# A change to a kernel

A Trainium2 kernel in raw Bass for eight cores. Each change is traced through the code before it is run; then its result is given, and at the end why.

## The inputs

From the reference program:

~~~python
D_MODEL = 1024
BATCH = 2
SEQ = 8192
DEPTH = 2
D_MIX = D_MODEL
HEAD_DIM = 64
N_HEADS = 8
N_KV_HEADS = 2
Q_PER_KV = N_HEADS // N_KV_HEADS
D_ATTN = N_HEADS * HEAD_DIM
D_KV = N_KV_HEADS * HEAD_DIM
WINDOW = 128
BLOCK = 128
N_GM_GROUPS = 8
GM_GROUP_DIM = 64
D_GM = N_GM_GROUPS * GM_GROUP_DIM
CHUNK = 128
D_IN = D_ATTN + 2 * D_KV + D_ATTN + 3 * D_GM
EPS = 1e-6
NEG_INF = -1e30
def setup_inputs(seed: int = 0) -> dict:
    key = jax.random.key(seed)
    ks = jax.random.split(key, 12)
    f32 = jnp.float32
    x = jax.random.normal(ks[0], (BATCH, SEQ, D_MODEL), f32)
    c = jax.random.normal(ks[1], (BATCH, D_MODEL), f32)
    w_ada = jax.random.normal(ks[2], (DEPTH, D_MODEL, 3 * D_MODEL), f32) * D_MODEL ** -0.5
    b_ada = jax.random.normal(ks[3], (DEPTH, 3 * D_MODEL), f32) * 0.02
    norm_gain = 1.0 + 0.01 * jax.random.normal(ks[4], (DEPTH, D_MODEL), f32)
    w_in = jax.random.normal(ks[5], (DEPTH, D_MODEL, D_IN), f32) * D_MODEL ** -0.5
    q_gain = 1.0 + 0.01 * jax.random.normal(ks[6], (DEPTH, HEAD_DIM), f32)
    k_gain = 1.0 + 0.01 * jax.random.normal(ks[7], (DEPTH, HEAD_DIM), f32)
    sink = jax.random.normal(ks[8], (DEPTH, N_HEADS), f32) * 0.5
    w_s = jax.random.normal(ks[9], (DEPTH, N_GM_GROUPS, CHUNK, CHUNK), f32) * (0.5 * CHUNK ** -0.5)
    b_s = 1.0 + 0.01 * jax.random.normal(ks[10], (DEPTH, N_GM_GROUPS, CHUNK), f32)
    w_out = jax.random.normal(ks[11], (DEPTH, D_MIX, D_MODEL), f32) * D_MIX ** -0.5
    return {"x": x, "c": c, "w_ada": w_ada, "b_ada": b_ada, "norm_gain": norm_gain,
            "w_in": w_in, "q_gain": q_gain, "k_gain": k_gain, "sink": sink,
            "w_s": w_s, "b_s": b_s, "w_out": w_out}
~~~

## The kernel

This version passes the check below. Parts that the changes do not touch are left out, as marked.

~~~python
import contextlib
import numpy as np
import ml_dtypes
import concourse.bass as bass
import concourse.mybir as mybir
from concourse.bass_utils import run_bass_kernel_spmd
F32 = mybir.dt.float32
BF16 = mybir.dt.bfloat16
AF = mybir.ActivationFunctionType
ALU = mybir.AluOpType
AX = mybir.AxisListType
D = 1024
SEQ = 8192
NCORES = 8
DEPTH = 2
# ... lines 16 to 22 left out
SECS = {"ga": (0, 512), "gg": (512, 512), "u": (1024, 512), "kv": (1536, 256), "vg": (1792, 512), "q": (2304, 512)}
class Queue:
# ... lines 25 to 27 left out
    def wait_ge(self, sem, value):
        if self.passed.get(sem, 0) < value:
            self.h.wait_ge(sem, value)
            self.passed[sem] = value
class Unit:
    def __init__(self, u, blocks, before):
        self.u, self.blocks, self.before = u, blocks, before
# ... lines 35 to 37 left out
        self.mixed = blocks[0][0] != blocks[-1][0]
        self.layer = blocks[0][0]
        self.pair = None
# ... lines 41 to 46 left out
def plan():
    lists = [[(0, 0)]] + [[(0, b), (0, b + 1)] for b in range(1, 18, 2)] + [[(0, 19), (1, 1)]]
    lists += [[(1, b), (1, b + 1)] for b in range(2, 17, 2)] + [[(1, 18)]]
    units, pairs = [], []
# ... lines 51 to 57 left out
    for n in units:
# ... lines 59 to 61 left out
    return units, pairs
def _bc_last(ap, n):
    return bass.AP(tensor=ap.tensor, offset=ap.offset, ap=[list(x) for x in ap.ap] + [[0, n]])
def build_program():
# ... lines 66 to 69 left out
    IN = "ExternalInput"
# ... lines 71 to 74 left out
    gate0_d = dram("gate0", [128, 8, D], F32, IN)
    ada1_d = dram("ada1", [128, 12, 8, 256], F32, IN)
    bada_gate_d = dram("bada_gate", [DEPTH, 1, D], F32, IN)
    w_in = {k: dram("w_" + k, [DEPTH, 128, 8, n], F32, IN) for k, (c, n) in SECS.items()}
    wsT_d = dram("wsT", [DEPTH, 128, 8, 128], F32, IN)
    bs_d = dram("bs", [4, DEPTH, 512], F32, IN)
    w_out = dram("w_out", [DEPTH, 128, 8, D], F32, IN)
# ... lines 82 to 84 left out
    def sb(name, shape, dt):
        return es.enter_context(nc.sbuf_tensor("sb_" + name, list(shape), dt))
    def sem(name):
        return es.enter_context(nc.semaphore(name))
# ... lines 89 to 95 left out
    Kz = [sb(f"Kz{kv}", [128, 8 * 128], BF16) for kv in range(2)]
    Vaug = sb("Vaug", [128, 8, 2, 128], BF16)
    Ec = sb("Ec", [128, 6, 512], BF16)
    WsT = sb("WsT", [128, DEPTH, 8, 128], BF16)
    Rb = sb("Rb", [128, DEPTH, 4, 128], BF16)
    gate_bc = sb("gate_bc", [128, DEPTH, D], F32)
    cond_bf = sb("cond_bf", [128, 8], BF16)
    zer = sb("zer", [128, 16], BF16)
    adacol = sb("adacol", [128, DEPTH, 16], F32)
    Gc = sb("Gc", [128, DEPTH, 8], F32)
    kg8 = sb("kg8", [128, DEPTH], F32)
    es_sl = sb("es_sl", [128, DEPTH, 4], F32)
# ... lines 108 to 128 left out
    bada_col = cols[:, 28:60].rearrange("p (l c) -> p l c", l=DEPTH)
    ng_col = cols[:, 60:76].rearrange("p (l c) -> p l c", l=DEPTH)
    qg_col, kg_col = cols[:, 76:78], cols[:, 78:80]
    sink_col = cols[:, 80:88].rearrange("p (l c) -> p l c", l=DEPTH)
    vsq = qsq[0]
    condbc = xh[:].bitcast(BF16)[:, 0:1024].rearrange("p (k n) -> p k n", k=8)
    ps = [es.enter_context(nc.psum_tensor(f"ps{i}", [128, 512], F32)) for i in range(8)]
    stg = gate_bc[:, 0, 0:512].rearrange("p (a b) -> p a b", a=4)
    stg2 = gate_bc[:, 1, 0:512].rearrange("p (a b) -> p a b", a=4)
    units, pairs = plan()
    place = {blk: (n, i) for n in units for i, blk in enumerate(n.blocks)}
# ... lines 140 to 144 left out
    for k in ("ga", "gg", "kv", "q"):
# ... lines 146 to 148 left out
    ada0_st = [WB[:, 2048 * i:2048 * (i + 1)] for i in range(7)] + [hT[2].rearrange("p a b -> p (a b)")]
    gate0_st = WB[:, 0:8192].rearrange("p (k n) -> p k n", k=8)
    ada1_st = [WB[:, 2048 * i:2048 * (i + 1)].rearrange("p (k n) -> p k n", k=8) for i in range(7)]
    d_cols, d_mats, d_tab, d_bs = sem("d_cols"), sem("d_mats"), sem("d_tab"), sem("d_bs")
# ... lines 153 to 159 stand in the diff
    d_w = {k: sem("d_w" + k) for k in SECS}
    d_wo = [sem(f"d_wo{h}") for h in range(2)]
    s_eps, s_stg, s_rbh, s_rbl, s_rb = sem("s_eps"), sem("s_stg"), sem("s_rbh"), sem("s_rbl"), sem("s_rb")
    s_cond, s_condbc, s_es, s_kg8, s_zero, s_zer = (sem("s_" + n) for n in ("cond", "condbc", "es", "kg8", "zero", "zer"))
    s_ada0, s_g0, s_ada1, s_adad, s_gc = (sem("s_" + n) for n in ("ada0", "g0", "ada1", "adad", "gc"))
    s_xsq, s_ml, s_ms, s_xr, s_tr, s_ht = (sem("s_" + n) for n in ("xsq", "ml", "ms", "xr", "tr", "ht"))
    s_pk, s_ksq, s_kss, s_tkl, s_tk, s_kp = (sem("s_" + n) for n in ("pk", "ksq", "kss", "tkl", "tk", "kp"))
    s_vv, s_va, s_vo = sem("s_vv"), sem("s_va"), sem("s_vo")
    s_ga, s_sg, s_gg, s_sgg, s_u, s_ug = (sem("s_" + n) for n in ("ga", "sg", "gg", "sgg", "u", "ug"))
    s_vg, s_vsq, s_vred, s_svl, s_sv, s_vn, s_gm, s_ygm = (
        sem("s_" + n) for n in ("vg", "vsq", "vred", "svl", "sv", "vn", "gm", "ygm"))
    s_q, s_qsq, s_qss, s_tql, s_tq, s_qn = (sem("s_" + n) for n in ("q", "qsq", "qss", "tql", "tq", "qn"))
    s_sc, s_pt, s_pv, s_dd, s_rl, s_rd, s_t, s_ya = (
        sem("s_" + n) for n in ("sc", "pt", "pv", "dd", "rl", "rd", "t", "ya"))
    s_out, s_om, s_oa = sem("s_out"), sem("s_om"), sem("s_oa")
    groups = []
    for n in units:
        if n.mixed:
# ... lines 178 to 181 left out
        return {6: [9, 10], 7: [11, 12]}.get(g, [g + 3] if g < 6 else [g + 5] if g < 16 else [])
    def turn_at(g):
        us = {7: [10, 11]}.get(g, [g + 3] if g < 7 else [g + 4] if g < 16 else [])
# ... lines 185 to 191 stand in the diff
    def kslot(n, i):
        return (n.u % 4) * 2 + i
    def keys(p, i, r):
# ... lines 195 to 197 left out
    def nth_x(n):
        return sum(m.xslot == n.xslot for m in units[:n.u + 1])
    def x_buf(n, i):
        if n.xslot is None:
            nth = {(0, 0): 1, (10, 0): 2, (10, 1): 3}[n.u, i]
            return xh, d_xh, 16 * nth
        return xres[n.xslot][i], d_x[n.xslot][i], 16 * nth_x(n)
    def stored(n, i):
        return d_st[n.xslot][i], 16 * sum(m.xslot == n.xslot and m.pair is not None for m in units[:n.u + 1])
# ... lines 207 to 213 stand in the diff
        def bank(i):
            if drained[i]:
                pe.wait_ge(*drained[i])
            return ps[i]
        def ada0():
# ... lines 219 to 229 left out
            drained[0] = (s_adad, 1)
        def gate0():
            pe.wait_ge(s_condbc, 1)
            for hf in range(2):
                bk = (0, 2)[hf]
                pg = bank(bk)
                for kc in range(8):
                    pe.wait_ge(d_gate0[kc // 4], 16)
                    m = nc.tensor.matmul(pg[:], lhsT=condbc[:, kc, :], rhs=gate0_st[:, kc, hf * 512:(hf + 1) * 512],
                                         start=(kc == 0), stop=(kc == 7))
                m.then_inc(s_g0, 1)
                drained[bk] = (s_adad, 2 + hf)
        def ada1(g, k, bk):
# ... lines 243 to 258 left out
            drained[bk] = (s_adad, 4 + pc)
        def turn(n, hf, bk):
            tb = bank(bk).bitcast(BF16)
            for c in range(4):
                for i in range(n.n):
                    pe.wait_ge(s_xr, n.before + i + 1)
                    m = nc.tensor.transpose(tb[:, c * 256 + i * 128:c * 256 + (i + 1) * 128],
                                            xr[i][:, (4 * hf + c) * 128:(4 * hf + c + 1) * 128], identb)
            m.then_inc(s_tr, 1)
            drained[bk] = (s_ht, 2 * n.u + hf + 1)
        def k_proj(n, bk):
            H = hT[n.u % 3]
            pk = bank(bk)
            parts = [(i, i + 1) for i in range(2)] if n.mixed else [(0, n.n)]
            for i0, i1 in parts:
                W = woff[n.blocks[i0][0], "kv"]
                pe.wait_ge(d_w["kv"], 16 * (n.blocks[i0][0] + 1))
# ... lines 276 to 281 left out
        def k_norm(n, bk):
            pe.wait_ge(s_ksq, n.u + 1)
            nc.tensor.matmul(ps[bk][:, 256:256 + n.w], lhsT=BD, rhs=ksq[:, 0:n.w], start=True, stop=True
                             ).then_inc(s_kss, 1)
        def v_proj(n, bk):
            H = hT[n.u % 3]
            pv = bank(bk)
            for i in range(n.n):
                W = woff[n.blocks[i][0], "kv"]
                for kc in range(8):
                    m = nc.tensor.matmul(pv[:, i * 128:(i + 1) * 128], lhsT=H[:, kc, i * 128:(i + 1) * 128],
                                         rhs=W[:, kc, 128:256], start=(kc == 0), stop=(kc == 7))
            m.then_inc(s_vv, 1)
            drained[bk] = (s_va, n.u + 1)
        def project(p, sec, jp, bk, signal, freed):
            H = hT[p.unit.u % 3]
            W = woff[p.l, sec]
            pe.wait_ge(d_w[sec], 16 * (p.l + 1))
# ... lines 300 to 308 left out
        def vgm(p, i, bk):
            H = hT[p.unit.u % 3]
            W = woff[p.l, "vg"]
            pe.wait_ge(d_w["vg"], 16 * (p.l + 1))
            o = bank(bk)
            for kc in range(8):
                m = nc.tensor.matmul(o[:], lhsT=H[:, kc, i * 128:(i + 1) * 128], rhs=W[:, kc, :],
                                     start=(kc == 0), stop=(kc == 7))
            m.then_inc(s_vg, 1)
# ... lines 318 to 324 stand in the diff
            for gr in range(8):
                m = nc.tensor.matmul(o[:, (gr // 2) * 128:(gr // 2 + 1) * 128], lhsT=vnpad[i][:, gr, :],
                                     rhs=WsT[:, p.l, gr, :], start=False, stop=(gr == 7), skip_group_check=True)
            m.then_inc(s_gm, 1)
            drained[bk] = (s_ygm, 2 * p.g + i + 1)
        def q_norm(p, jp, bk):
            qss = bank(bk)
            pe.wait_ge(s_qsq, 2 * p.g + jp + 1)
            nc.tensor.matmul(qss[:], lhsT=BD, rhs=qsq[jp][:], start=True, stop=True).then_inc(s_qss, 1)
            drained[bk] = (s_tql, 2 * p.g + jp + 1)
        def score(p, i, kv, r):
            if p is None:
                return
            t = (i * 2 + kv) * 3 + r
# ... lines 339 to 341 left out
            nc.tensor.matmul(sc[:], lhsT=identb, rhs=Ec[:, kv * 3 + r, :], start=True, stop=False)
            n, j = keys(p, i, r)
            pe.wait_ge(s_kp, n.u + 1)
            pe.wait_ge(s_qn, 2 * p.g + 2)
            nc.tensor.matmul(sc[:], lhsT=Kz[kv][:, kslot(n, j) * 128:(kslot(n, j) + 1) * 128],
                             rhs=QnT[p.g % 2][:, :, i * 128:(i + 1) * 128], start=False, stop=True).then_inc(s_sc, 1)
            drained[bk] = (s_pt, 12 * p.g + t + 1)
        def weigh(p, i, kv):
            if p is None:
                return
            bk = 5 + kv
            o = bank(bk)
            for r in range(3):
# ... lines 355 to 357 left out
                pe.wait_ge(s_pt, 12 * p.g + (i * 2 + kv) * 3 + r + 1)
                m = nc.tensor.matmul(o[:], lhsT=Vaug[:, kslot(n, j), kv, :], rhs=PT[kv * 3 + r][:], start=(r == 0),
# ... lines 360 to 362 left out
        def out(p, i, hf, bk):
# ... lines 364 to 366 left out
            for c in range(8):
# ... lines 368 to 374 left out
                m = nc.tensor.matmul(o[:], lhsT=y, rhs=Wout[:, c, hf * 512:(hf + 1) * 512],
                                     start=(c == 0), stop=(c == 7))
            m.then_inc(s_out, 1)
            drained[bk] = (s_oa, 4 * p.g + 2 * i + hf + 1)
# ... lines 379 to 451 stand in the diff
        turn(units[0], 1, 2)
        turn(units[1], 0, 7)
        turn(units[1], 1, 3)
# ... lines 455 to 460 left out
    def scalar_program():
        ac = Queue(nc.scalar)
        def square(gi):
            k = gi % 2
            if gi >= 2:
                ac.wait_ge(s_ml, gi - 1)
            for j, (n, i) in enumerate(groups[gi]):
                x, s, v = x_buf(n, i)
                ac.wait_ge(s, v)
                ac.wait_ge(s_tr, 2 * n.u)
                nc.scalar.activation(out=xr[i][:], in_=x[:], func=AF.Square, accum_out=ssb[k][:, j:j + 1]
                                     ).then_inc(s_xsq, 1)
        def scale(gi):
# ... lines 474 to 476 left out
            ac.wait_ge(s_xsq, n.before + i + 1)
            ac.wait_ge(s_eps, 1)
            if gi >= 2:
                pn, pi = groups[gi - 2][-1]
                ac.wait_ge(s_xr, pn.before + pi + 1)
            nc.scalar.activation(out=msb[k][:, 0:w], in_=ssb[k][:, 0:w], func=AF.Ln, bias=eps_col[:, 0:1],
                                 scale=1.0 / D).then_inc(s_ml, 1)
            ac.wait_ge(s_ml, gi + 1)
            nc.scalar.activation(out=msb[k][:, 0:w], in_=msb[k][:, 0:w], func=AF.Exp, scale=-0.5).then_inc(s_ms, 1)
        def gate_attn(p, jp, bk):
            ac.wait_ge(s_ga, 2 * p.g + jp + 1)
            if p.g >= 2:
                ac.wait_ge(s_t, 2 * (p.g - 2) + 2)
            nc.scalar.activation(out=sg[p.g % 2][:, 2 * jp:2 * jp + 2, :],
                                 in_=ps[bk].rearrange("p (a b) -> p a b", a=2), func=AF.Silu).then_inc(s_sg, 1)
        def gate_gmlp(p, jp, bk):
            ac.wait_ge(s_gg, 2 * p.g + jp + 1)
            ac.wait_ge(s_ug, 2 * p.g)
            nc.scalar.activation(out=sgg[:, 2 * jp:2 * jp + 2, :], in_=ps[bk].rearrange("p (a b) -> p a b", a=2),
                                 func=AF.Silu).then_inc(s_sgg, 1)
        def k_square(n, bk):
            ac.wait_ge(s_pk, n.u + 1)
            ac.wait_ge(s_kss, n.u)
            nc.scalar.activation(out=ksq[:, 0:n.w], in_=ps[bk][:, 0:n.w], func=AF.Square).then_inc(s_ksq, 1)
        def k_scale(n, bk):
            ac.wait_ge(s_kss, n.u + 1)
            ac.wait_ge(s_kp, n.u)
            nc.scalar.activation(out=tk[:, 0:n.w], in_=ps[bk][:, 256:256 + n.w], func=AF.Ln, bias=eps_col[:, 0:1],
                                 scale=1.0 / 64).then_inc(s_tkl, 1)
            ac.wait_ge(s_tkl, n.u + 1)
            nc.scalar.activation(out=tk[:, 0:n.w], in_=tk[:, 0:n.w], func=AF.Exp, scale=-0.5).then_inc(s_tk, 1)
        def v_square(p, i, bk):
# ... lines 509 to 515 stand in the diff
            ac.wait_ge(s_vred, n)
            nc.scalar.activation(out=ssv[i][:], in_=ssv[i][:], func=AF.Ln, bias=eps_col[:, 0:1],
                                 scale=1.0 / 64).then_inc(s_svl, 1)
            ac.wait_ge(s_svl, n)
            nc.scalar.activation(out=ssv[i][:], in_=ssv[i][:], func=AF.Exp, scale=-0.5).then_inc(s_sv, 1)
# ... lines 521 to 527 stand in the diff
            ac.wait_ge(s_qss, n)
            ac.wait_ge(s_qn, n - 2)
            nc.scalar.activation(out=tq[jp][:], in_=ps[bk][:], func=AF.Ln, bias=eps_col[:, 0:1],
                                 scale=1.0 / 64).then_inc(s_tql, 1)
            ac.wait_ge(s_tql, n)
            nc.scalar.activation(out=tq[jp][:], in_=tq[jp][:], func=AF.Exp, scale=-0.5).then_inc(s_tq, 1)
        def prob(p, i, kv, r):
            if p is None:
                return
            t = (i * 2 + kv) * 3 + r
            ac.wait_ge(s_sc, 12 * p.g + t + 1)
            ac.wait_ge(s_pv, 4 * p.g + 2 * i + kv - 1)
            nc.scalar.activation(out=PT[kv * 3 + r][:], in_=ps[3 + t % 2][:], func=AF.Exp).then_inc(s_pt, 1)
        def invert(p, i):
            if p is None:
                return
            n = 2 * p.g + i + 1
            ac.wait_ge(s_dd, 2 * n)
            nc.scalar.activation(out=rden[:], in_=rden[:], func=AF.Ln).then_inc(s_rl, 1)
            ac.wait_ge(s_rl, n)
            nc.scalar.activation(out=rden[:], in_=rden[:], func=AF.Exp, scale=-1.0).then_inc(s_rd, 1)
        def step(g):
# ... lines 550 to 597 stand in the diff
                square(10)
                scale(10)
        ac.wait_ge(d_cols, 16)
# ... lines 601 to 607 left out
        invert(pairs[-1], 1)
    def vector_program():
        ve = Queue(nc.vector)
# ... lines 611 to 616 left out
        def modulate(n, hf, bk):
            tb = ps[bk].bitcast(BF16)
            ve.wait_ge(s_gc, n.blocks[-1][0] + 1)
            if n.u >= 3:
# ... lines 621 to 627 stand in the diff
                for i0, i1 in parts:
                    l = n.blocks[i0][0]
                    kc = 4 * hf + c
                    x = nc.vector.tensor_scalar(
                        out=hT[n.u % 3][:, kc, i0 * 128:i1 * 128], in0=tb[:, c * 256 + i0 * 128:c * 256 + i1 * 128],
                        scalar1=Gc[:, l, kc:kc + 1], scalar2=adacol[:, l, kc:kc + 1], op0=ALU.mult, op1=ALU.add)
            x.then_inc(s_ht, 1)
        def k_place(n, bk):
# ... lines 636 to 640 left out
            parts = [(i, i + 1) for i in range(2)] if n.mixed else [(0, n.n)]
            for i0, i1 in parts:
                l = n.blocks[i0][0]
                for kv in range(2):
                    half = slice(kv * 64, (kv + 1) * 64)
                    x = nc.vector.scalar_tensor_tensor(
                        out=Kz[kv][half, kslot(n, i0) * 128:(kslot(n, i0) + i1 - i0) * 128],
                        in0=ps[bk][half, i0 * 128:i1 * 128], scalar=kg8[half, l:l + 1],
                        in1=tk[half, i0 * 128:i1 * 128], op0=ALU.mult, op1=ALU.mult)
            x.then_inc(s_kp, 1)
        def v_place(n, bk):
            ve.wait_ge(s_vv, n.u + 1)
            ve.wait_ge(s_pv, 4 * done_with(n))
            for i, (l, b) in enumerate(n.blocks):
                v0 = Vaug[:, kslot(n, i), 0, 0:64]
                to = bass.AP(tensor=v0.tensor, offset=v0.offset, ap=[list(v0.ap[0]), [192, 2], [1, 64]])
                x = nc.vector.tensor_scalar(out=to, in0=ps[bk][:, i * 128:(i + 1) * 128].rearrange(
                    "p (a e) -> p a e", a=2), scalar1=vmask[:, b:b + 1], scalar2=None, op0=ALU.mult)
            x.then_inc(s_va, 1)
        def gated_u(p, jp, bk):
            ve.wait_ge(s_u, 2 * p.g + jp + 1)
            ve.wait_ge(s_sgg, 2 * p.g + jp + 1)
            ve.wait_ge(s_ygm, 2 * p.g)
            nc.vector.tensor_tensor(out=ug[:, 2 * jp:2 * jp + 2, :], in0=ps[bk].rearrange("p (a b) -> p a b", a=2),
                                    in1=sgg[:, 2 * jp:2 * jp + 2, :], op=ALU.mult).then_inc(s_ug, 1)
        def v_reduce(p, i):
            n = 2 * p.g + i + 1
            ve.wait_ge(s_vsq, n)
            ve.wait_ge(s_vn, n - 2)
            nc.vector.tensor_reduce(out=ssv[i][:], in_=vsq[:].rearrange("p (g e) -> p g e", e=64), axis=AX.X,
                                    op=ALU.add).then_inc(s_vred, 1)
        def v_norm(p, i, bk):
            n = 2 * p.g + i + 1
            vb = vnpad[i][:, 0, 0:64]
            to = bass.AP(tensor=vb.tensor, offset=vb.offset, ap=[list(vb.ap[0]), [256, 4], [192, 2], [1, 64]])
            rv = ssv[i][:, 0:1]
            by = bass.AP(tensor=rv.tensor, offset=rv.offset, ap=[list(rv.ap[0]), [2, 4], [1, 2], [0, 64]])
            ve.wait_ge(s_sv, n)
            ve.wait_ge(s_gm, n - 2)
            nc.vector.tensor_tensor(out=to, in0=ps[bk].rearrange("p (pr two e) -> p pr two e", two=2, e=64), in1=by,
                                    op=ALU.mult).then_inc(s_vn, 1)
        def mixed(p, i, bk):
            ve.wait_ge(s_gm, 2 * p.g + i + 1)
            ve.wait_ge(s_ug, 2 * p.g + 2)
            ve.wait_ge(s_out, 4 * (p.g - 2) + 2 * i + 2)
            nc.vector.tensor_tensor(out=yTm[p.g % 2][:, :, i * 128:(i + 1) * 128],
                                    in0=ps[bk].rearrange("p (a b) -> p a b", a=4),
                                    in1=ug[:, :, i * 128:(i + 1) * 128], op=ALU.mult).then_inc(s_ygm, 1)
        def q_place(p, jp, bk):
            n = 2 * p.g + jp + 1
            ve.wait_ge(s_q, n)
            ve.wait_ge(s_tq, n)
            ve.wait_ge(s_sc, 12 * (p.g - 1))
            nc.vector.scalar_tensor_tensor(
                out=QnT[p.g % 2][:, 2 * jp:2 * jp + 2, :].rearrange("p a b -> p (a b)"), in0=ps[bk][:],
                scalar=qg_col[:, p.l:p.l + 1], in1=tq[jp][:], op0=ALU.mult, op1=ALU.mult).then_inc(s_qn, 1)
        def denominator(p, i, kv):
            if p is None:
                return
            d = slice(64 * (1 - kv), 64 * (1 - kv) + 64)
            o = slice(64 * kv, 64 * kv + 64)
            ve.wait_ge(s_pv, 4 * p.g + 2 * i + kv + 1)
            ve.wait_ge(s_ya, 2 * p.g + i)
            ve.wait_ge(s_es, 1)
            nc.vector.tensor_tensor(out=rden[o, :].rearrange("p (a b) -> p a b", a=4),
                                    in0=ps[5 + kv][d, :].rearrange("p (a b) -> p a b", a=4),
                                    in1=_bc_last(es_sl[d, p.l, :], 128), op=ALU.add).then_inc(s_dd, 1)
        def attend(p, i):
            if p is None:
                return
            n = 2 * p.g + i + 1
            ve.wait_ge(s_t, n)
            ve.wait_ge(s_out, 4 * (p.g - 1) + 2 * i + 2)
            for kv in range(2):
                h = slice(64 * kv, 64 * kv + 64)
                x = nc.vector.tensor_tensor(out=yTa[i][h], in0=ps[5 + kv][h, :].rearrange("p (a b) -> p a b", a=4),
                                            in1=rden[h, :].rearrange("p (a b) -> p a b", a=4), op=ALU.mult)
            x.then_inc(s_ya, 1)
        def out(p, i, hf, bk):
            if p is None:
                return
            n = 4 * p.g + 2 * i + hf + 1
            cols = slice(hf * 512, (hf + 1) * 512)
            xs = xres[p.unit.xslot][i][:, cols]
            ve.wait_ge(s_out, n)
            ve.wait_ge(s_adad, 3 if p.l == 0 else 15)
            nc.vector.tensor_tensor(out=ps[bk][:], in0=ps[bk][:], in1=gate_bc[:, p.l, cols], op=ALU.mult
                                    ).then_inc(s_om, 1)
            ve.wait_ge(s_om, n)
            nc.vector.tensor_tensor(out=xs, in0=ps[bk][:], in1=xs, op=ALU.add).then_inc(s_oa, 1)
        def ada1(g, k, bk):
# ... lines 732 to 735 left out
            if pc < 8:
                nc.vector.tensor_tensor(out=adacol[:, 1, 2 * pc:2 * pc + 2], in0=ps[bk][:, 0:2],
                                        in1=bada_col[:, 1, 2 * pc:2 * pc + 2], op=ALU.add).then_inc(s_adad, 1)
                if pc == 7:
                    ve.wait_ge(s_adad, 11)
                    nc.vector.scalar_tensor_tensor(out=Gc[:, 1], in0=adacol[:, 1, 8:16], scalar=1.0, in1=ng_col[:, 1],
                                                   op0=ALU.add, op1=ALU.mult).then_inc(s_gc, 1)
            else:
                cols = slice((pc - 8) * 256, (pc - 7) * 256)
# ... lines 745 to 750 stand in the diff
                nc.vector.tensor_copy(out=Rb[:, l], in_=st).then_inc(s_rbh, 1)
                ve.wait_ge(s_rbh, l + 1)
                nc.vector.tensor_tensor(out=st[64:128], in0=st[64:128], in1=Rb[64:128, l], op=ALU.subtract
                                        ).then_inc(s_rbl, 1)
                ve.wait_ge(s_rbl, l + 1)
                nc.vector.tensor_copy(out=Rb[64:128, l], in_=st[64:128]).then_inc(s_rb, 1)
# ... lines 757 to 816 stand in the diff
        nc.vector.memset(eps_col[:], EPS).then_inc(s_eps, 1)
        nc.vector.memset(zer[:], 0.0).then_inc(s_zer, 1)
        nc.vector.memset(gate_bc[:, :, 0:512], 0.0).then_inc(s_stg, 1)
# ... lines 820 to 823 left out
        ve.wait_ge(s_xr, units[0].upto)
# ... lines 825 to 827 left out
        nc.vector.tensor_tensor(out=adacol[:, 0], in0=ps[0][:, 0:16], in1=bada_col[:, 0], op=ALU.add
                                ).then_inc(s_adad, 1)
        ve.wait_ge(s_adad, 1)
        nc.vector.scalar_tensor_tensor(out=Gc[:, 0], in0=adacol[:, 0, 8:16], scalar=1.0, in1=ng_col[:, 0],
                                       op0=ALU.add, op1=ALU.mult).then_inc(s_gc, 1)
        modulate(units[0], 0, 1)
        modulate(units[0], 1, 2)
        modulate(units[1], 0, 7)
        modulate(units[1], 1, 3)
        for g in range(-1, NPAIR):
            step(g)
        attend(pairs[-1], 1)
        out(pairs[-1], 1, 0, 0)
        out(pairs[-1], 1, 1, 1)
    def gpsimd_program():
        po = Queue(nc.gpsimd)
        def load_sec(l, k):
            nc.gpsimd.dma_start(out=woff[l, k], in_=w_in[k][l]).then_inc(d_w[k], 16)
# ... lines 846 to 861 left out
        def weight(p, i):
# ... lines 863 to 865 left out
            po.wait_ge(s_sg, 2 * p.g + 2)
            r = rden[:].rearrange("p (a b) -> p a b", a=4)
            nc.gpsimd.tensor_tensor(out=r, in0=r, in1=sg[p.g % 2][:, :, i * 128:(i + 1) * 128], op=ALU.mult
                                    ).then_inc(s_t, 1)
        def step(g):
            prev, a, b = at_step(g)
# ... lines 872 to 899 stand in the diff
            nc.gpsimd.dma_start(out=ada0_st[kc], in_=ada0_d[:, kc]).then_inc(d_ada0[kc], 16)
        for kv in range(2):
# ... lines 902 to 917 stand in the diff
        weight(pairs[-1], 1)
    def sync_program():
        sy = Queue(nc.sync)
        def load_x(n, i):
# ... lines 922 to 924 left out
            if l == 1:
                frm = x1_d
                sy.wait_ge(*stored(*place[0, b]))
            nc.sync.dma_start(out=x[:], in_=frm[b * 128:(b + 1) * 128, :]).then_inc(s, 16)
        def store(p, i):
# ... lines 930 to 933 left out
            sy.wait_ge(s_oa, 4 * p.g + 2 * i + 2)
            nc.sync.dma_start(out=to, in_=xres[p.unit.xslot][i][:]).then_inc(d_st[p.unit.xslot][i], 16)
        def refill(p):
# ... lines 937 to 939 left out
            for i in range(n.n):
                sy.wait_ge(*stored(p.unit, i))
# ... lines 942 to 944 left out
        sy.wait_ge(s_stg, 1)
        nc.sync.dma_start(out=gate_bc[0:128:32, :, 0:512], in_=bs_d).then_inc(d_bs, 16)
        load_x(units[0], 0)
        for i in range(2):
            load_x(units[1], i)
# ... lines 950 to 962 stand in the diff
        for g in range(-1, NPAIR):
            prev, a, b = at_step(g)
            store(prev, 1)
            refill(prev)
            if g == 5:
                sy.wait_ge(s_ada1, 12)
                load_x(units[10], 0)
            store(a, 0)
            if g == 6:
                sy.wait_ge(s_xr, units[10].before + 1)
                load_x(units[10], 1)
        store(pairs[-1], 1)
        for s in range(4):
            for i in range(2):
                last = max((m for m in units if m.xslot == s and m.pair), key=lambda m: m.u)
                sy.wait_ge(*stored(last, i))
# ... lines 979 to 984 left out
def _host_constants():
# ... lines 986 to 989 left out
    for kv in range(2):
        for r in range(3):
            dist = (128 + ql - kl, np.abs(ql - kl), 128 + kl - ql)[r]
            for j in range(4):
                E[:, kv * 3 + r, j, :] = np.where(dist <= 128, -slopes[kv * 4 + j] * dist, MASKV)
# ... lines 995 to 1008 left out
def make_in_maps(x, c, w_ada, b_ada, norm_gain, w_in, q_gain, k_gain, sink, w_s, b_s, w_out):
# ... lines 1010 to 1014 left out
    cols = {"q": perm, "kv": np.arange(512, 768), "ga": 768 + perm, "u": np.arange(1280, 1792),
            "vg": np.arange(1792, 2304), "gg": np.arange(2304, 2816)}
    rows = np.concatenate([perm, np.arange(512, 1024)])
    shared = {
        "ada0": _rows(w_ada[0][:, 0:2048]),
        "gate0": _rows(w_ada[0][:, 2048:3072]),
        "ada1": np.ascontiguousarray(_rows(w_ada[1]).reshape(128, 8, 12, 256).transpose(0, 2, 1, 3)),
        "bada_gate": np.ascontiguousarray(b_ada[:, 2048:3072].reshape(DEPTH, 1, D)),
        "wsT": np.ascontiguousarray(w_s.transpose(0, 3, 1, 2)),
        "bs": np.ascontiguousarray(np.stack([b_s[:, i % 2::2].reshape(DEPTH, 512) for i in range(4)])),
# ... lines 1025 to 1032 left out
    for core in range(NCORES):
# ... lines 1034 to 1043 left out
        per += [b_ada[l, 0:2048].reshape(16, 128).T for l in range(DEPTH)]
        per += [norm_gain[l].reshape(8, 128).T for l in range(DEPTH)]
        per += [np.tile(g.T, (2, 1)) for g in (q_gain, k_gain)]
        per += [np.repeat(sink[l].reshape(2, 4)[::-1], 64, axis=0) for l in range(DEPTH)]
# ... lines 1048 to 1065 left out
~~~

## The check

Each version is built for the chip and then run in the instruction-level simulator with its race detector on. The run must end, and the outputs must be finite and agree with the reference within bounds. A version can fail by a data race, a semaphore race, a deadlock, NaN or inf, wrong values, a read of memory that it has not written, or a refusal by the build. The simulator fills memory that was never written with NaN and refuses most reads of bytes that still belong to an earlier tile. The race detector takes semaphore waits and drains, with what follows from them, as order. Queue order serves between TensorE's matmuls and transposes, except in the row-tile case below; on another engine it does not order a compute instruction's write after an earlier compute instruction's read, whatever the distance. It also counts as data races, when nothing orders them, two engines on one PSUM bank and 32-partition quadrant, reads included; two matmuls from different row tiles of one tiling mode into one bank and quadrant; and two Pool instructions in which different Q7 cores both read or both write the same 16 partitions, the cores being counted from each operand's start partition. A wait on an engine's compute instruction covers its earlier compute instructions. Most reads of SBUF or PSUM bytes last written under another tensor's name are refused, padding included.

## Change 1, to the kernel above

~~~diff
--- before.py
+++ after.py
@@ -153,7 +153,8 @@
     d_gbias = [sem(f"d_gbias{l}") for l in range(DEPTH)]
     d_x = [[sem(f"d_x{s}_{i}") for i in range(2)] for s in range(4)]
     d_st = [[sem(f"d_st{s}_{i}") for i in range(2)] for s in range(4)]
-    d_xh, d_wst = sem("d_xh"), sem("d_wsT")
+    d_xh = sem("d_xh")
+    d_wst = [sem(f"d_wsT{l}") for l in range(DEPTH)]
     d_ada0 = [sem(f"d_ada0_{k}") for k in range(8)]
     d_gate0 = [sem(f"d_gate0_{k}") for k in range(2)]
     d_ada1 = [sem(f"d_ada1_{k}") for k in range(7)]
@@ -185,7 +186,7 @@
         return [units[u] for u in us]
     def kv_at(g):
         us = {-1: [0, 1], 8: [10, 11]}.get(g, [g + 2] if g < 8 else [g + 3])
-        return [units[u] for u in us]
+        return [units[u] for u in us if u < len(units)]
     def at_step(g):
         p = [pairs[i] if 0 <= i < NPAIR else None for i in (g - 1, g, g + 1)]
         return p[0], p[1], p[2]
@@ -207,7 +208,7 @@
     def after(n):
         return next((m for m in units[n.u + 1:] if m.xslot == n.xslot), None)
     def ada1_piece(g, k):
-        return (g - 1) * 3 + k if 1 <= g <= 4 else None
+        return (g - 2) * 3 + k if 2 <= g <= 5 else None
     def tensor_program():
         pe = Queue(nc.tensor)
         drained = [None] * 8
@@ -318,7 +319,7 @@
             drained[bk] = (s_vn, 2 * p.g + i + 1)
         def gmlp(p, i, bk):
             o = bank(bk)
-            pe.wait_ge(d_wst, 16 * DEPTH)
+            pe.wait_ge(d_wst[p.l], 16)
             pe.wait_ge(s_rb, DEPTH)
             nc.tensor.matmul(o[:], lhsT=Lb, rhs=Rb[:, p.l], start=True, stop=False, skip_group_check=True)
             pe.wait_ge(s_vn, 2 * p.g + i + 1)
@@ -379,73 +380,80 @@
         def step(g):
             prev, a, b = at_step(g)
             turns, kvs = turn_at(g), kv_at(g)
-            if b:
-                project(b, "ga", 0, 0, s_ga, s_sg)
-                project(b, "ga", 1, 7, s_ga, s_sg)
-                project(b, "gg", 0, 2, s_gg, s_sgg)
-                project(b, "gg", 1, 1, s_gg, s_sgg)
-                ada1(g, 0, 0)
+            late = g == 1
+            if a:
+                project(a, "ga", 0, 0, s_ga, s_sg)
+                project(a, "ga", 1, 7, s_ga, s_sg)
+                project(a, "gg", 0, 2, s_gg, s_sgg)
+                project(a, "gg", 1, 1, s_gg, s_sgg)
+            ada1(g, 0, 0)
+            score(a, 0, 0, 0)
+            if not late:
                 out(prev, 1, 0, 0)
-                score(a, 0, 0, 0)
+            score(a, 0, 0, 1)
+            if not late:
                 out(prev, 1, 1, 7)
-                score(a, 0, 0, 1)
-                project(b, "u", 0, 2, s_u, s_ug)
-                ada1(g, 1, 0)
-                score(a, 0, 0, 2)
-                project(b, "u", 1, 1, s_u, s_ug)
-                ada1(g, 2, 7)
-                score(a, 0, 1, 0)
-            else:
-                score(a, 0, 0, 0)
-                score(a, 0, 0, 1)
-                score(a, 0, 0, 2)
-                score(a, 0, 1, 0)
-                out(prev, 1, 0, 0)
-                out(prev, 1, 1, 7)
+            score(a, 0, 0, 2)
+            if a:
+                vgm(a, 0, 2)
+            score(a, 0, 1, 0)
+            if a:
+                project(a, "u", 0, 1, s_u, s_ug)
+            weigh(a, 0, 0)
+            score(a, 0, 1, 1)
+            if a:
+                project(a, "u", 1, 7, s_u, s_ug)
             if len(turns) > 1:
                 turn(turns[0], 0, 7)
-                turn(turns[0], 1, 2)
+                turn(turns[0], 1, 0)
             for n in kvs[:-1]:
                 k_proj(n, 0)
                 v_proj(n, 7)
                 k_norm(n, 0)
-            k_proj(kvs[-1], 0)
-            weigh(a, 0, 0)
-            score(a, 0, 1, 1)
-            if b:
-                vgm(b, 0, 2)
-            k_norm(kvs[-1], 0)
+            if kvs:
+                k_proj(kvs[-1], 0)
             score(a, 0, 1, 2)
-            v_proj(kvs[-1], 7)
-            if b:
-                vgm(b, 1, 1)
+            if a:
+                vgm(a, 1, 1)
+            if kvs:
+                k_norm(kvs[-1], 0)
             weigh(a, 0, 1)
             score(a, 1, 0, 0)
+            if late:
+                gate0()
+                for i in range(2):
+                    out(prev, i, 0, 2)
+                    out(prev, i, 1, 7)
+            if kvs:
+                v_proj(kvs[-1], 2)
             if b:
-                project(b, "q", 0, 0, s_q, s_qn)
+                project(b, "q", 0, 7, s_q, s_qn)
             score(a, 1, 0, 1)
+            if a:
+                gmlp(a, 0, 0)
             if b:
                 project(b, "q", 1, 2, s_q, s_qn)
             score(a, 1, 0, 2)
             if b:
-                gmlp(b, 0, 1)
-                q_norm(b, 0, 7)
+                q_norm(b, 0, 1)
             weigh(a, 1, 0)
+            if turns:
+                turn(turns[-1], 0, 0)
             score(a, 1, 1, 0)
             if b:
-                q_norm(b, 1, 1)
-            if turns:
-                turn(turns[-1], 0, 7)
+                q_norm(b, 1, 7)
+            if a:
+                gmlp(a, 1, 1)
             score(a, 1, 1, 1)
-            if b:
-                gmlp(b, 1, 0)
-            if g == 0:
-                gate0()
-            out(a, 0, 0, 1)
+            if g != 0:
+                out(a, 0, 0, 2)
+            ada1(g, 1, 1)
             score(a, 1, 1, 2)
             if turns:
-                turn(turns[-1], 1, 2)
-            out(a, 0, 1, 7)
+                turn(turns[-1], 1, 0)
+            ada1(g, 2, 1)
+            if g != 0:
+                out(a, 0, 1, 7)
             weigh(a, 1, 1)
         pe.wait_ge(d_mats, 16)
         turn(units[0], 0, 1)
@@ -509,7 +517,7 @@
             n = 2 * p.g + i + 1
             ac.wait_ge(s_vg, n)
             ac.wait_ge(s_vred, n - 1)
-            ac.wait_ge(s_qss, 2 * p.g)
+            ac.wait_ge(s_qss, 2 * p.g + 2)
             nc.scalar.activation(out=vsq[:], in_=ps[bk][:], func=AF.Square).then_inc(s_vsq, 1)
         def v_scale(p, i):
             n = 2 * p.g + i + 1
@@ -521,7 +529,7 @@
         def q_square(p, jp, bk):
             ac.wait_ge(s_q, 2 * p.g + jp + 1)
             ac.wait_ge(s_qss, 2 * p.g + jp - 1)
-            ac.wait_ge(s_vred, 2 * p.g + 2)
+            ac.wait_ge(s_vred, 2 * p.g)
             nc.scalar.activation(out=qsq[jp][:], in_=ps[bk][:], func=AF.Square).then_inc(s_qsq, 1)
         def q_scale(p, jp, bk):
             n = 2 * p.g + jp + 1
@@ -550,48 +558,52 @@
             prev, a, b = at_step(g)
             kvs, norms = kv_at(g), norm_at(g)
             invert(prev, 1)
-            if b:
-                gate_attn(b, 0, 0)
-                gate_attn(b, 1, 7)
-                gate_gmlp(b, 0, 2)
-                gate_gmlp(b, 1, 1)
+            if a:
+                gate_attn(a, 0, 0)
+                gate_attn(a, 1, 7)
+                gate_gmlp(a, 0, 2)
+                gate_gmlp(a, 1, 1)
             if g == 7:
                 square(11)
                 scale(11)
             prob(a, 0, 0, 0)
             prob(a, 0, 0, 1)
             prob(a, 0, 0, 2)
+            if a:
+                v_square(a, 0, 2)
             prob(a, 0, 1, 0)
+            prob(a, 0, 1, 1)
+            if a:
+                v_scale(a, 0)
             for n in kvs[:-1]:
                 k_square(n, 0)
                 k_scale(n, 0)
-            k_square(kvs[-1], 0)
-            prob(a, 0, 1, 1)
-            if b:
-                v_square(b, 0, 2)
-            k_scale(kvs[-1], 0)
+            if kvs:
+                k_square(kvs[-1], 0)
             prob(a, 0, 1, 2)
-            if b:
-                v_scale(b, 0)
+            if a:
+                v_square(a, 1, 1)
+            if kvs:
+                k_scale(kvs[-1], 0)
+            if a:
+                v_scale(a, 1)
+            prob(a, 1, 0, 0)
             if norms:
                 gi = 12 if g == 7 else norms[0]
                 square(gi)
                 scale(gi)
+            invert(a, 0)
             if b:
-                v_square(b, 1, 1)
-            invert(a, 0)
-            prob(a, 1, 0, 0)
-            if b:
-                v_scale(b, 1)
-                q_square(b, 0, 0)
+                q_square(b, 0, 7)
             prob(a, 1, 0, 1)
             if b:
                 q_square(b, 1, 2)
             prob(a, 1, 0, 2)
             if b:
-                q_scale(b, 0, 7)
-                q_scale(b, 1, 1)
+                q_scale(b, 0, 1)
             prob(a, 1, 1, 0)
+            if b:
+                q_scale(b, 1, 7)
             prob(a, 1, 1, 1)
             prob(a, 1, 1, 2)
             if g == 6:
@@ -621,7 +633,8 @@
                 m = units[n.u - 3]
                 ve.wait_ge(s_vv, m.u + 1)
                 if m.pair:
-                    ve.wait_ge(s_q, 2 * m.pair.g + 2)
+                    ve.wait_ge(s_vg, 2 * m.pair.g + 2)
+                    ve.wait_ge(s_u, 2 * m.pair.g + 2)
             ve.wait_ge(s_tr, 2 * n.u + hf + 1)
             parts = [(i, i + 1) for i in range(2)] if n.mixed else [(0, n.n)]
             for c in range(4):
@@ -745,6 +758,13 @@
                 ve.wait_ge(d_gbias[1], 16)
                 nc.vector.tensor_tensor(out=gate_bc[:, 1, cols], in0=ps[bk][:, 0:256], in1=gate_bc[:, 1, cols],
                                         op=ALU.add).then_inc(s_adad, 1)
+        def gate0():
+            ve.wait_ge(d_gbias[0], 16)
+            for hf in range(2):
+                ve.wait_ge(s_g0, hf + 1)
+                cs = slice(hf * 512, (hf + 1) * 512)
+                nc.vector.tensor_tensor(out=gate_bc[:, 0, cs], in0=ps[(0, 2)[hf]][:], in1=gate_bc[:, 0, cs],
+                                        op=ALU.add).then_inc(s_adad, 1)
         def tables():
             ve.wait_ge(d_bs, 16)
             for l, st in enumerate((stg, stg2)):
@@ -757,60 +777,65 @@
         def step(g):
             prev, a, b = at_step(g)
             turns, kvs, norms = turn_at(g), kv_at(g), norm_at(g)
+            late = g == 1
             attend(prev, 1)
             if g == -1:
                 tables()
             ada1(g, 0, 0)
-            out(prev, 1, 0, 0)
-            out(prev, 1, 1, 7)
+            if not late:
+                out(prev, 1, 0, 0)
+                out(prev, 1, 1, 7)
             if g == 7:
                 normed(11)
-            if b:
-                gated_u(b, 0, 2)
-            ada1(g, 1, 0)
-            if b:
-                gated_u(b, 1, 1)
-            ada1(g, 2, 7)
+            if a:
+                v_reduce(a, 0)
+                gated_u(a, 0, 1)
+            denominator(a, 0, 0)
+            if a:
+                v_norm(a, 0, 2)
+                gated_u(a, 1, 7)
             if g == 7:
                 modulate(turns[0], 0, 7)
-                modulate(turns[0], 1, 2)
+                modulate(turns[0], 1, 0)
             for n in kvs[:-1]:
                 v_place(n, 7)
                 k_place(n, 0)
-            denominator(a, 0, 0)
-            if b:
-                v_reduce(b, 0)
-                v_norm(b, 0, 2)
-            k_place(kvs[-1], 0)
-            v_place(kvs[-1], 7)
+            if a:
+                v_reduce(a, 1)
             denominator(a, 0, 1)
+            if kvs:
+                k_place(kvs[-1], 0)
+            if a:
+                v_norm(a, 1, 1)
+            if late:
+                gate0()
+                for i in range(2):
+                    out(prev, i, 0, 2)
+                    out(prev, i, 1, 7)
+            if kvs:
+                v_place(kvs[-1], 2)
             if norms:
                 normed(12 if g == 7 else norms[0])
+            attend(a, 0)
+            if a:
+                mixed(a, 0, 0)
             if b:
-                v_reduce(b, 1)
-                v_norm(b, 1, 1)
-            attend(a, 0)
-            if b:
-                mixed(b, 0, 1)
-                q_place(b, 0, 0)
+                q_place(b, 0, 7)
             denominator(a, 1, 0)
+            if turns:
+                modulate(turns[-1], 0, 0)
             if b:
                 q_place(b, 1, 2)
+            if a:
+                mixed(a, 1, 1)
+            if g != 0:
+                out(a, 0, 0, 2)
+            ada1(g, 1, 1)
             if turns:
-                modulate(turns[-1], 0, 7)
-            if b:
-                mixed(b, 1, 0)
-            if g == 0:
-                for hf in range(2):
-                    ve.wait_ge(s_g0, hf + 1)
-                    ve.wait_ge(d_gbias[0], 16)
-                    cs = slice(hf * 512, (hf + 1) * 512)
-                    nc.vector.tensor_tensor(out=gate_bc[:, 0, cs], in0=ps[(0, 2)[hf]][:], in1=gate_bc[:, 0, cs],
-                                            op=ALU.add).then_inc(s_adad, 1)
-            out(a, 0, 0, 1)
-            if turns:
-                modulate(turns[-1], 1, 2)
-            out(a, 0, 1, 7)
+                modulate(turns[-1], 1, 0)
+            ada1(g, 2, 1)
+            if g != 0:
+                out(a, 0, 1, 7)
             denominator(a, 1, 1)
             if g == 6:
                 normed(10)
@@ -872,28 +897,28 @@
             weight(prev, 1)
             for n in kv_at(g):
                 ones(n)
-            if g == 7:
+            if g == 8:
                 po.wait_ge(s_u, 18)
                 load_sec(1, "u")
             if g == 9:
                 po.wait_ge(s_out, 36)
                 load_wout(1)
             weight(a, 0)
-            if g == 0:
+            if g == 1:
                 po.wait_ge(s_g0, 2)
                 for pc in range(7):
                     load_ada1(pc)
-            if g == 2:
+            if g == 3:
                 for pc in range(7, 10):
                     load_ada1(pc)
-            if g == 3:
+            if g == 4:
                 for pc in range(10, 12):
                     load_ada1(pc)
-            if g == 4:
+            if g == 5:
                 po.wait_ge(s_ada1, 12)
                 for k in ("ga", "gg", "kv", "q"):
                     load_sec(1, k)
-            if g == 7:
+            if g == 8:
                 po.wait_ge(s_vg, 18)
                 load_sec(1, "vg")
         for kc in range(8):
@@ -902,16 +927,15 @@
             nc.gpsimd.memset(Kz[kv][:], 0.0)
         nc.gpsimd.memset(vnpad[0][:], 0.0)
         nc.gpsimd.memset(vnpad[1][:], 0.0).then_inc(s_zero, 1)
-        for k in ("ga", "gg", "u", "kv", "vg"):
+        for k in ("q", "kv", "ga", "gg", "vg", "u"):
             load_sec(0, k)
-        for l in range(DEPTH):
-            nc.gpsimd.dma_start(out=WsT[:, l], in_=wsT_d[l]).then_inc(d_wst, 16)
-        load_sec(0, "q")
+        nc.gpsimd.dma_start(out=WsT[:, 0], in_=wsT_d[0]).then_inc(d_wst[0], 16)
         po.wait_ge(s_ada0, 1)
         for h in range(2):
             nc.gpsimd.dma_start(out=gate0_st[:, 4 * h:4 * h + 4], in_=gate0_d[:, 4 * h:4 * h + 4]
                                 ).then_inc(d_gate0[h], 16)
         load_wout(0)
+        nc.gpsimd.dma_start(out=WsT[:, 1], in_=wsT_d[1]).then_inc(d_wst[1], 16)
         po.wait_ge(d_cols, 16)
         for g in range(-1, NPAIR):
             step(g)
@@ -950,13 +974,13 @@
         sy.wait_ge(d_ada0[5], 16)
         for i in range(2):
             load_x(units[2], i)
-        sy.wait_ge(d_w["ga"], 16)
+        sy.wait_ge(d_w["q"], 16)
         nc.sync.dma_start(out=Ec[:], in_=e_d).then_inc(d_tab, 16)
         sy.wait_ge(s_rb, DEPTH)
         for l in range(DEPTH):
             nc.sync.dma_start(out=gate_bc[:, l, :], in_=bada_gate_d[l].partition_broadcast(128)
                               ).then_inc(d_gbias[l], 16)
-        sy.wait_ge(d_w["vg"], 16)
+        sy.wait_ge(d_w["ga"], 16)
         for n in units[3:5]:
             for i in range(2):
                 load_x(n, i)
~~~

### Trace

Step 1. Hunks in order.
- `d_wst` becomes two semaphores, one per layer.
- `kv_at` gains `if u < len(units)`.
- `ada1_piece` moves from steps 1–4 to 2–5.
- `gmlp` waits on `d_wst[p.l]`.
- PE `step`: ga, gg, u, vgm and gmlp now serve `a`; q stays on `b`. Banks are reassigned, gate0 moves to step 1, and pair 0's `out` waits for it.
- `v_square` waits for `s_qss` 2g+2; `q_square` for `s_vred` 2g.
- ACT `step` is reordered.
- `modulate` waits on `s_vg` and `s_u` in place of `s_q`.
- DVE gains `gate0()`, and its `step` is reordered.
- Pool load triggers move one step later; the initial load order changes.
- Sync waits on `d_w["q"]` and `d_w["ga"]`.

Step 2. Index ranges. `plan` gives units 0, 1–9 (layer 0), 10 mixed, 11–18, 19: 20 units. The constants 18 and 36 fit 9 pairs in layer 0, so pairs 0–8 are units 1–9, pairs 9–16 are units 11–18, and steps run −1 to 16. `kv_at(16)` is [19], so the new filter removes nothing.

Step 3. Can hT be overwritten while `a` still needs it? At step g < 7 the turn is unit g+3, on the buffer of unit g, whose pair g−1 finished u and vg in step g−1. At step 7, unit 10 replaces unit 7 (pair 6, finished), and unit 11 replaces unit 8, which is `a`; its turn comes after `vgm(a, 1, 1)` on PE. At step 8, unit 12 replaces unit 9 = `a`, again after. `ve.wait_ge(s_vg, 2 * m.pair.g + 2)` covers the readers: vgm i=1 is the last of the pair's uses, and q, kv, ga, gg come before it on PE. For m = 10 there is no pair, and `s_vv` 11 covers its k and v.

Step 4. vsq is qsq[0]. `v_square(a)` overwrites it after `s_qss` 2g+2, meaning both q_norms of `a`, run in step g−1. `q_square(b, 0)` overwrites it after `s_vred` 2(g+1), both reductions of `a`, which DVE issues before `denominator(a, 0, 1)`. Neither wait points forward: at step 0, q_norm of pair 0 was run at step −1. No cycle, no race.

Step 5. PSUM banks in a middle step.
- Bank 0: ga0 (`s_sg`), ada1 (`s_adad`), out (`s_oa`), k, gmlp 0 (`s_ygm`), two turns (`s_ht`). The hidden end of `k_proj` presumably leaves `s_kp`.
- Bank 7: ga1, out, u1 (`s_ug`), q0 (`s_qn`), q_norm 1 (`s_tql`), out.
- Bank 2: gg0, vgm 0 (`s_vn`), v (`s_va`), q1 (`s_qn`), out.
- Bank 1: gg1 (`s_sgg`), u0 (`s_ug`), vgm 1 (`s_vn`), q_norm 0 (`s_tql`), gmlp 1 (`s_ygm`), ada1 twice (`s_adad`).

Does each wait cover every reader? q0 in bank 7 is read by ACT's `q_square` and DVE's `q_place`; q_place waits `s_tq`, which follows the square through q_norm 0. vgm's bank is read by `v_square` and then by `v_norm` behind `s_sv`. The banks and numbers agree between PE, ACT and DVE, including `v_place(kvs[-1], 2)` and `modulate(turns[-1], 1, 0)`.

Step 6. Deadlock, first half of a step. PE's `out(prev, 1, 0, 0)` needs attend(prev,1), hence Pool's weight and ACT's `invert(prev, 1)`, which opens the ACT step. `v_reduce(a, 0)` needs `v_square(a, 0, 2)` after prob t=2; PE reaches vgm after score t=2 with no wait on DVE beyond the outs, which DVE issues earlier. `v_norm(a, 0, 2)` needs `v_scale` after prob t=4; score t=4 needs u0 in bank 1 and weigh(0,0), neither of which needs v_norm. u1 in bank 7 waits for `s_oa` of an earlier DVE instruction. vgm 1 waits `s_ug` 2g+1, from `gated_u(a, 0, 1)`, also issued before. This half moves.

Step 7. Second half. DVE's `normed` needs ACT's scale, which stands before `invert(a, 0)`; that needs both denominators, issued before `normed`. gmlp 0 needs `s_vn` 2g+1 and bank 0. PE then waits for q_norm 0's `s_qsq`, which ACT issues after invert(a,0). turn 0 needs mixed(a,0), whose `s_gm` PE has already passed. q_norm 1 needs `q_place(b, 0, 7)`, needing q_scale 0, placed before prob t=9. `out(a, 0, 0, 2)` needs q_place 1, needing q_scale 1 after prob t=9, whose score precedes q_norm 1. All edges point backward.

Step 8. Step 1, the late case. PE: score t=6, then gate0. Bank 0 needs k_place and bank 2 needs `v_norm(a, 0, 2)`; DVE issues both before `gate0()`. gate0 leaves `s_adad` at 3, matching `out`'s wait for layer 0. Four outs alternate banks 2 and 7 in the same order on both engines; `s_out` runs 1–4 and `s_oa` likewise. `attend(a, 0)` for pair 1 needs `s_out` ≥ 2 and follows. yTa[0] and yTm[0] of pair 0 are intact until then: mixed of pair 1 writes yTm[1].

Step 9. Does the delayed `s_oa` starve Sync? At g=0 `store(a, 0)` waits for `s_oa` 2, met in step 1. Units 1–4 are already loaded; unit 5 comes with pair 0's refill at g=1 and is normed at step 2. At g=5 the refill for unit 9 stands before `sy.wait_ge(s_ada1, 12)`, so it is not held up.

Step 10. ada1. Pieces 0–2 fall in step 2, 9–11 in step 5. Pool loads 0–6 at g=1 after `s_g0` 2, 7–9 at g=3, 10–11 at g=4, ahead of their use; reused slots 0–4 held pieces 0–4, consumed in steps 2 and 3. `s_adad` after piece 7 is 3+8 = 11, as waited. xh, which holds condbc, is refilled only after `s_ada1` 12. The layer 1 weights go into WB after the same count. The hidden load waits are not judged.

Step 11. Remaining loads. Layer 1 u loads at g=8 after `s_u` 18, which PE reaches in step 8 without further Pool work, since weight(prev,1) precedes. vg after `s_vg` 18 likewise; both are used first at step 9. Wout waits `s_out` 36, reached early in step 9. WsT[1] has its own semaphore, so no count mixes two DMAs. For q and ga, the second increment follows PE's wait for the first load.

Step 12. Buffers: sgg waits `s_ug` 2g, ug waits `s_ygm` 2g, sg waits `s_t` of pair g−2, vnpad waits `s_gm` n−2, QnT[b%2] waits `s_sc` 12·a.g. Each still fits with the stages moved. The tail uses banks 0 and 1, both left on `s_ygm` by the gmlps of pair 16.

Step 13. No fault was found. The riskiest access is the modulate of unit 12 at step 8 over the hT buffer of `a`; `ve.wait_ge(s_vg, 2 * m.pair.g + 2)` closes it. Next is vsq over qsq[0], closed by `s_qss` 2g+2. The remaining doubt lies in hidden lines. The forecast is a pass.

Verdict before the run: it passes the check (chance of passing: 87 in 100).

### Result

The version passed the check.

## Why change 1 passed

A near version failed with a semaphore race:

~~~text
SemaphoreRace: PE (I-521) waits for semaphore $123 d_wsT >= 16, which can be met by Pool (I-8935) (incremented it to 16) and also by Pool (I-8941) (incremented it to 32): on hardware the wait may pass after either.
~~~

From that version to this one:

~~~diff
--- before.py
+++ after.py
@@ -154,5 +154,6 @@
     d_x = [[sem(f"d_x{s}_{i}") for i in range(2)] for s in range(4)]
     d_st = [[sem(f"d_st{s}_{i}") for i in range(2)] for s in range(4)]
-    d_xh, d_wst = sem("d_xh"), sem("d_wsT")
+    d_xh = sem("d_xh")
+    d_wst = [sem(f"d_wsT{l}") for l in range(DEPTH)]
     d_ada0 = [sem(f"d_ada0_{k}") for k in range(8)]
     d_gate0 = [sem(f"d_gate0_{k}") for k in range(2)]
@@ -319,5 +320,5 @@
         def gmlp(p, i, bk):
             o = bank(bk)
-            pe.wait_ge(d_wst, 16 * (p.l + 1))
+            pe.wait_ge(d_wst[p.l], 16)
             pe.wait_ge(s_rb, DEPTH)
             nc.tensor.matmul(o[:], lhsT=Lb, rhs=Rb[:, p.l], start=True, stop=False, skip_group_check=True)
@@ -929,5 +930,5 @@
         for k in ("q", "kv", "ga", "gg", "vg", "u"):
             load_sec(0, k)
-        nc.gpsimd.dma_start(out=WsT[:, 0], in_=wsT_d[0]).then_inc(d_wst, 16)
+        nc.gpsimd.dma_start(out=WsT[:, 0], in_=wsT_d[0]).then_inc(d_wst[0], 16)
         po.wait_ge(s_ada0, 1)
         for h in range(2):
@@ -935,5 +936,5 @@
                                 ).then_inc(d_gate0[h], 16)
         load_wout(0)
-        nc.gpsimd.dma_start(out=WsT[:, 1], in_=wsT_d[1]).then_inc(d_wst, 16)
+        nc.gpsimd.dma_start(out=WsT[:, 1], in_=wsT_d[1]).then_inc(d_wst[1], 16)
         po.wait_ge(d_cols, 16)
         for g in range(-1, NPAIR):
~~~

The place that could most easily break is the pair of `WsT` loads. Both are Pool DMAs into different slices, and the wait in `gmlp` must show that the layer's own slice has landed. Here `gmlp` has `pe.wait_ge(d_wst[p.l], 16)` and each DMA increments its own semaphore once, so 16 on `d_wst[0]` can only come from the load of `WsT[:, 0]`.

The near version kept one semaphore and waited for `16 * (p.l + 1)`. Its message says that the PE wait for `d_wsT >= 16` "can be met by Pool (I-8935) (incremented it to 16) and also by Pool (I-8941) (incremented it to 32)": the loads of `WsT[:, 0]` and `WsT[:, 1]`, the only two printed instructions that increment that semaphore. Nothing makes the second load wait for a PE step that passed the first wait, or for the first load's own increments. The DMA skill page gives the chip's side: two DMAs in flight that share a semaphore can fill each other's count, so 16 need not mean that the first has landed.

The kernel before the change also shared one semaphore, but `pe.wait_ge(d_wst, 16 * DEPTH)` asked for the full 32, which needs both loads whole.

The moved stages hold by their own waits, such as `s_vg` and `s_u` in `modulate`.

The trace in hindsight. The forecast was right. Step 11 decided the near version's point: "WsT[1] has its own semaphore, so no count mixes two DMAs" is what the message confirms. Step 7 gives a true but incomplete reason: "turn 0 needs mixed(a,0), whose `s_gm` PE has already passed". DVE's `mixed` waits for `s_ug` 2g+2 too; `gated_u(a, 1, 7)` stands earlier, so the conclusion stays. Step 6's "no wait on DVE beyond the outs" is too narrow: `score` also waits for `s_kp` and `s_qn`, and in steps 2 to 5 bank 0 waits for the `s_adad` of `ada1(g, 0, 0)`; DVE issues those earlier as well, so that conclusion stays too. Step 1's "Pool load triggers move one step later" misses that the `load_wout(1)` trigger stays at step 9. These printed counts recompute: 20 units, 17 pairs, `s_adad` 3 after gate0 and 11 after piece 7. Step 5's `s_kp` for `k_proj`, step 9's refill for unit 9 and step 10's load waits rested on left-out lines; the pass settles those for the simulator only.

To carry over. When two DMAs that may be in flight together fill slices needed at different times, check that a wait for the first slice is on a semaphore that the other DMA does not increment, or that the wait asks for the full count of both.
